# A change to a kernel

A Trainium2 kernel in raw Bass. Each change is traced through the code before it is run; then its result is given, and at the end why.

## The inputs

From the reference program:

~~~python
D_MODEL = 1024
BATCH = 1
SEQ = 512
DEPTH = 2
N_HEADS = 8
Q_LORA = 256
KV_LORA = 128
QK_NOPE = 64
QK_ROPE = 32
QK_DIM = QK_NOPE + QK_ROPE
V_DIM = 64
ATTN_WIDTH = N_HEADS * V_DIM
ROPE_THETA = 10000.0
Q_BLOCK = 128
D_SSM = 512
GROUP_CH = 16
N_GROUPS = D_SSM // GROUP_CH
STATE = 64
DT_MIN = 0.001
DT_MAX = 0.1
D_FF = ((8 * D_MODEL + 3 * 256 - 1) // (3 * 256)) * 256
IN_COLS = Q_LORA + KV_LORA + QK_ROPE + D_SSM + 2 * D_MODEL
EPS = 1e-6
kernel_name = "mla_s5_gated_hybrid_encoder"
_drawn_inputs = setup_inputs
def setup_inputs(seed: int = 0) -> dict:
    key = jax.random.key(seed)
    ks = jax.random.split(key, 32)
    def nrm(k, shape, fan_in):
        return jax.random.normal(k, shape, jnp.float32) * (fan_in ** -0.5)
    def gain(k, shape):
        return 1.0 + 0.02 * jax.random.normal(k, shape, jnp.float32)
    L = DEPTH
    n_idx = jnp.arange(STATE, dtype=jnp.float32)
    lam_re = -0.5 + 0.01 * jax.random.normal(ks[15], (L, 2, N_GROUPS, STATE), jnp.float32)
    lam_im = math.pi * n_idx + 0.01 * jax.random.normal(ks[16], (L, 2, N_GROUPS, STATE), jnp.float32)
    log_dt = jax.random.uniform(ks[17], (L, 2, N_GROUPS), jnp.float32,
                                minval=math.log(DT_MIN), maxval=math.log(DT_MAX))
    return {
        "x": jax.random.normal(ks[0], (BATCH, SEQ, D_MODEL), jnp.float32),
        "norm1_g": gain(ks[1], (L, D_MODEL)),
        "w_in": nrm(ks[2], (L, D_MODEL, IN_COLS), D_MODEL),
        "q_lat_g": gain(ks[3], (L, Q_LORA)),
        "w_uq": nrm(ks[4], (L, Q_LORA, N_HEADS * QK_DIM), Q_LORA),
        "kv_lat_g": gain(ks[5], (L, KV_LORA)),
        "w_uk": nrm(ks[6], (L, KV_LORA, N_HEADS * QK_NOPE), KV_LORA),
        "w_uv": nrm(ks[7], (L, KV_LORA, N_HEADS * V_DIM), KV_LORA),
        "q_norm_g": gain(ks[8], (L, QK_DIM)),
        "k_norm_g": gain(ks[9], (L, QK_DIM)),
        "w_attn_up": nrm(ks[10], (L, ATTN_WIDTH, D_MODEL), ATTN_WIDTH),
        "ssm_lam_re": lam_re,
        "ssm_lam_im": lam_im,
        "ssm_log_dt": log_dt,
        "ssm_b_re": nrm(ks[11], (L, 2, N_GROUPS, STATE, GROUP_CH), 2 * GROUP_CH),
        "ssm_b_im": nrm(ks[12], (L, 2, N_GROUPS, STATE, GROUP_CH), 2 * GROUP_CH),
        "ssm_c_re": nrm(ks[13], (L, 2, N_GROUPS, GROUP_CH, STATE), 2 * STATE),
        "ssm_c_im": nrm(ks[14], (L, 2, N_GROUPS, GROUP_CH, STATE), 2 * STATE),
        "ssm_d": jax.random.normal(ks[18], (L, D_SSM), jnp.float32),
        "w_glu": nrm(ks[19], (L, D_SSM, 2 * D_MODEL), D_SSM),
        "w_o": nrm(ks[20], (L, D_MODEL, D_MODEL), D_MODEL),
        "norm2_g": gain(ks[21], (L, D_MODEL)),
        "w_ffn_gate": nrm(ks[22], (L, D_MODEL, D_FF), D_MODEL),
        "w_ffn_up": nrm(ks[23], (L, D_MODEL, D_FF), D_MODEL),
        "w_ffn_down": nrm(ks[24], (L, D_FF, D_MODEL), D_FF),
    }
def setup_inputs(seed=0):
    import zlib
    import numpy as np
    out = dict(_drawn_inputs(seed))
    spreads = {}
    factors = {'norm1_g': 7.756,
     'q_lat_g': 8.0,
     'kv_lat_g': 8.0,
     'q_norm_g': 8.0,
     'k_norm_g': 8.0,
     'ssm_lam_re': 8.0,
     'ssm_b_re': 3.269,
     'ssm_b_im': 3.287,
     'ssm_c_re': 3.261,
     'ssm_c_im': 3.247,
     'norm2_g': 2.679}
    for name, (base, spread) in spreads.items():
        noise = np.random.default_rng([zlib.crc32(name.encode()), seed]).standard_normal(out[name].shape)
        drawn = base * np.exp(spread * noise) if base else spread * noise
        out[name] = jnp.asarray(drawn.astype(out[name].dtype))
    for name, factor in factors.items():
        out[name] = (out[name] * factor).astype(out[name].dtype)
    return out
~~~

## The kernel

This version passes the check below. Parts that the changes do not touch are left out, as marked.

~~~python
from contextlib import ExitStack
import numpy as np
import concourse.bass as bass
from concourse import mybir
ALU = mybir.AluOpType
ACT = mybir.ActivationFunctionType
AX = mybir.AxisListType
F32 = mybir.dt.float32
F32R = mybir.dt.float32r
P = 128
D_MODEL, SEQ, DEPTH = 1024, 512, 2
HEADS, QK, NOPE, ROPE, VD = 8, 96, 64, 32, 64
Q_LORA, KV_LORA = 256, 128
D_SSM, GCH, STATE = 512, 16, 64
D_FF = ((8 * D_MODEL + 3 * 256 - 1) // (3 * 256)) * 256
EPS = 1e-6
THETA = 10000.0
KT = D_MODEL // P
# ... lines 19 to 33 left out
HC = D_MODEL // 2
# ... lines 35 to 47 left out
HTOK = SEQ // 2
X2, X1, X3, X5, X6, X7, X4 = range(7)
PRODUCTS = {"P2": (0, 0, X2), "P1": (0, 1, X1), "P5": (1, 0, X5), "P6": (1, 1, X6), "P3": (2, 0, X3),
# ... lines 51 to 65 left out
for h in range(len(PARTS)):
    for q in range(first_of(h), last_of(h) + 1):
        for name in ("P2", "P1", "P5", "P4", "P6", "P3", "P7"):
# ... lines 69 to 95 left out
def build(nc, xT, stream, gcols, gqk, grows, dskip, params, cmat, rope, ident_in, out):
    with ExitStack() as ctx:
# ... lines 98 to 101 left out
        X = sb("X", [P, KT, SEQ])
        stage = sb("stage", [P, STAGES, 1024])
# ... lines 104 to 109 left out
        ones = sb("ones", [P, P])
        eps = sb("eps", [P, 1])
# ... lines 112 to 117 left out
        SS = sb("SS", [P, SEQ])
        RS = sb("RS", [P, SEQ])
# ... lines 120 to 185 left out
        S = r.take("S", [P, 2, C8, NCH])
# ... lines 187 to 189 left out
        Yt = SS
# ... lines 191 to 237 left out
        of = RS
# ... lines 239 to 245 left out
        rt = SS[:].rearrange("p (o t h q) -> p o t h q", o=4, t=TT, h=2)
# ... lines 247 to 262 left out
        part_sums = r.take("part_sums", [P, 2, 3, HTOK])
# ... lines 264 to 269 left out
        GX = r.take("GX", [P, 4, SEQ])
        XT = r.take("XT", [P, 2, 4, HTOK])
        r = Region(fast_at)
        XLr = r.take("XLr", [P, 6, 4, HTOK], F32R)
        sq1 = r.take("sq1", [P, 2, SEQ])
        wsum = r.take("wsum", [P, 4, QT])
        stage_more = r.take("stage_more", [P, 2, 1024])
        XH = nc.alloc_sbuf_tensor_at("XH", [P, 7, 4, HTOK], F32R, offset=gates_at)
        XL0 = nc.alloc_sbuf_tensor_at("XL0", [P, 4, HTOK], F32R, offset=gates_at + 7 * 4 * HTOK * 4)
# ... lines 279 to 282 left out
        def xl_of(o):
            return XL0 if o == X2 else XLr[:, o - 1]
# ... lines 285 to 289 left out
        ps = ctx.enter_context(nc.psum_tensor("ps", [P, 8, SEQ], F32))
# ... lines 291 to 306 left out
        stat_ready = sem("stat_ready")
        rms_ready = sem("rms_ready")
        rs_ready = sem("rs_ready")
# ... lines 310 to 373 left out
        xm_ready = sem("xm_ready")
        x2h_ready = sem("x2h_ready")
        x2_ready = sem("x2_ready")
# ... lines 377 to 399 left out
        s34_ready = sem("s34_ready")
        op_hi = [sem(f"op_hi{i}") for i in range(4)]
        op_lo = [sem(f"op_lo{i}") for i in range(4)]
# ... lines 403 to 410 left out
        gx_ready = sem("gx_ready")
        xb_hi = sem("xb_hi")
# ... lines 413 to 426 left out
        def _(sp):
            def raw(n):
                if n >= RAWS:
                    sp.wait_ge(slab_done, RING + n - RAWS + 1)
                sp.dma_start(raw_slab(n), stream[n]).then_inc(raw_loaded[n % RAWS], 16)
            def staged_slab(g):
                if g >= RAW + STAGES:
                    sp.wait_ge(wl_ready, g - STAGES + 1 - RAW)
                i = (g - RAW) % STAGES
                sp.dma_start(stage[:, i, :], stream[g]).then_inc(staged[i], 16)
            def store_cp(b):
                sp.wait_ge(cp_ready, b + 1)
                sp.dma_start(ctd_scr[0, b, :, 0:CPN], CPp[0][:]).then_inc(cp_stored, 16)
            def store_input_map(b):
                sp.wait_ge(inT_ready, 2 * b + 2)
                sp.dma_start(in_scr[0, b], input_map_of(0, b)[:].rearrange("p r c q -> p (r c q)"))\
                    .then_inc(in_stored[b % 2], 16)
            def store_taps(b):
                sp.wait_ge(k_ready, b + 1)
                for q in range(PG):
                    for gi in range(2):
# ... lines 448 to 450 left out
                        sp.dma_start(toep_scr[0, b, :, :, 2 * q + gi, :].rearrange("t c o -> c t o"), shifted)\
                            .then_inc(k_stored[b % 2], 16)
            def store_turns():
                sp.wait_ge(tr_ready, 1)
                for r in range(2):
                    at = CPN + r * C8 * NCH
                    sp.dma_start(ctd_scr[0, :, :, at:at + C8 * NCH].rearrange("b p q -> p b q"),
                                 TRa[0][:, r].rearrange("p (b c) k -> p b (c k)", b=BLOCKS)).then_inc(tr_stored, 16)
            def load_input(b):
                sp.wait_ge(in_stored[b], 16)
                sp.dma_start(InT[b][:].rearrange("p r c q -> p (r c q)"), in_scr[0, b]).then_inc(v_loaded[b], 16)
                sp.wait_ge(u_sent[b], 16)
                sp.dma_start(U[b][:].rearrange("p g k -> p (g k)"),
                             u_scr[b].rearrange("s (c g) k -> (s c) (g k)", g=BG)).then_inc(v_loaded[b], 16)
            def load_output(b):
                sp.wait_ge(cp_stored, 16 * (b + 1))
                sp.wait_ge(tr_stored, 32)
                sp.dma_start(CPTR[b][:], ctd_scr[0, b]).then_inc(ctd_loaded[b], 16)
            def load_taps(b):
                sp.dma_start(Toep[b][:].rearrange("p g o -> p (g o)"),
                             toep_scr[0, b].rearrange("t c g o -> (t c) (g o)")).then_inc(toep_loaded[b], 16)
            sp.dma_start(raw_slab(0)[:, 0:2 * P], stream[0, :, 0:2 * P]).then_inc(first_loaded, 16)
            for k in range(KT):
                sp.dma_start(X[:, k, :], xT[k]).then_inc(x_loaded[k], 16)
                if k == 0:
                    sp.dma_start(raw_slab(0)[:, 2 * P:], stream[0, :, 2 * P:]).then_inc(raw_loaded[0], 16)
                if k == 3:
                    sp.dma_start(par[0][:], params[0]).then_inc(par_loaded, 16)
# ... lines 479 to 481 left out
            for src, dst in ((ident_in, identm[:]), (dskip, dsk[:].rearrange("p a g -> p (a g)")), (rope, csb[:].rearrange("p a t h -> p (a t h)"))):
                sp.dma_start(dst, src).then_inc(const_loaded, 16)
            sp.dma_start(Call[0][:].rearrange("p b r c -> p (b r c)"), cmat[0]).then_inc(call_loaded, 16)
# ... lines 485 to 504 left out
            store_cp(3)
            staged_slab(RAW + 2)
            staged_slab(RAW + 3)
            sp.wait_ge(k_ps, BLOCKS)
            sp.wait_ge(cp_stored, 16 * BLOCKS)
            load_output(1)
            for i in range(2):
                sp.wait_ge(k_stored[i], 256)
            load_taps(1)
            for g in range(RAW + 4, LAST):
                staged_slab(g)
            def fast_slab(z):
                sp.dma_start(fast_stage(z), stream[LAST + z]).then_inc(fast_staged[z % 4], 16)
            def freed_by_pair(q, i):
                sp.wait_ge(s34_ready, q + 1)
                if i:
                    sp.wait_ge(op_lo[3], q + 1)
            for z in range(2):
                sp.wait_ge(wl_ready, LAST + z - STAGES + 1 - RAW)
                fast_slab(z)
            sp.wait_ge(slab_done, RING + SLABS * (DEPTH - 1) + S_GLU)
            for z in range(2, 4):
                fast_slab(z)
            for h in range(len(PARTS)):
                for q in range(first_of(h), last_of(h) + 1):
                    for i in range(2):
                        z = pair_slab(q) + i + 4
                        if z < FAST:
                            freed_by_pair(q, i)
                            fast_slab(z)
                for m in range(KT):
                    z = down_slab(h, m) + 4
                    if z < FAST:
                        sp.wait_ge(wl_ready, plain(h, m) + 1 - RAW)
                        fast_slab(z)
            for k in range(KT):
                sp.wait_ge(x_ready, KT * (DEPTH - 1) + k + 1)
                sp.dma_start(out[k], X[:, k, :]).then_inc(stored, 16)
            sp.wait_ge(stored, 16 * KT)
        @block.gpsimd
        def _(pool):
            pool.memset(ones[:], 1.0)
            pool.memset(eps[:], EPS)
# ... lines 548 to 629 left out
            for q in range(FB):
                s = fast_slot(3)
                pool.wait_ge(op_hi[3], q + 1)
                pool.tensor_tensor(wl[:, s, 0:QT], fast_stage(pair_slab(q) + 1)[:, QT:2 * QT],
                                   wh[:, s, 0:QT].bitcast(F32), ALU.subtract).then_inc(op_lo[3], 1)
        @block.scalar
        def _(act):
# ... lines 637 to 644 left out
            def normed_x(l, k):
# ... lines 646 to 649 left out
                copy(xgh[:, k, :], X[:, k, :], scale=gcol[:, GCOLS * l + k:GCOLS * l + k + 1]).then_inc(xh_ready, 1)
            def gain_slab(n):
# ... lines 652 to 656 left out
                for i in range(count):
                    part = raw_slab(n)[:, i * w:(i + 1) * w]
                    last = copy(part, part, scale=gcol[:, first + i:first + i + 1])
                last.then_inc(raw_ready, 1)
            def squared_x(l, k):
# ... lines 662 to 665 left out
                act.activation(sq[:, k % 2, :], X[:, k, :], ACT.Square).then_inc(xsq_ready, 1)
# ... lines 667 to 677 left out
            def trigs(l):
# ... lines 679 to 681 left out
                act.activation(rt_[:, 0, :], sm[:, 1, :], ACT.Exp, scale=float(CHUNK))
# ... lines 683 to 686 left out
            def scaled_gain(l):
                act.wait_ge(gain_loaded, 32 * l + 32)
                copy(gcol2[:, 0:1], gcol2[:, 0:1], scale=SM_SCALE)
# ... lines 690 to 759 left out
            def turned_latents(l, c):
                act.wait_ge(latT_ps, LC * l + c + 1)
                at = GCOLS * l + 2 * KT + c
                copy(latTh[:, c, :], ps[:, LAT_BANK[l][c], :], scale=gcol[:, at:at + 1]).then_inc(latTh_ready, 1)
# ... lines 764 to 785 left out
            for l in range(0, DEPTH):
# ... lines 787 to 802 left out
                act.wait_ge(stat_ready, 2 * l + 1)
                act.activation(RS[:], ps[:, 4, :], ACT.Sqrt, bias=eps[:], scale=1.0 / D_MODEL).then_inc(rms_ready, 1)
# ... lines 805 to 839 left out
                for t in range(TT):
                    copy(LZ[:, t, :], ps[:, 4 + t, 0:LAT], scale=rscol[:, t:t + 1]).then_inc(lat_copied, 1)
# ... lines 842 to 844 left out
                for t in range(TT):
                    act.activation(ps[:, 4 + t, 0:Q_LORA], LZ[:, t, 0:Q_LORA], ACT.Square, accum_out=lst[:, 0, t:t + 1])
                    act.activation(ps[:, 4 + t, Q_LORA:LC * P], LZ[:, t, Q_LORA:LC * P], ACT.Square,
                                   accum_out=lst[:, 1, t:t + 1])
                    act.activation(ps[:, 4 + t, LC * P:LAT], LZ[:, t, LC * P:LAT], ACT.Square,
                                   accum_out=kss[:, t:t + 1])
                act.drain()
                act.activation(lst[:, 0, :], lst[:, 0, :], ACT.Sqrt, bias=eps[:], scale=1.0 / Q_LORA)
                act.activation(lst[:, 1, :], lst[:, 1, :], ACT.Sqrt, bias=eps[:], scale=1.0 / KV_LORA).then_inc(lat_rms, 1)
# ... lines 854 to 937 left out
                def root(first, last):
                    act.wait_ge(qk_ss, PAIRS * l + last)
                    act.activation(ast[:, first:last], ast[:, first:last], ACT.Sqrt, bias=eps[:], scale=1.0 / QK).then_inc(qk_rms, 1)
# ... lines 941 to 949 left out
                def turned(hp, i):
# ... lines 951 to 953 left out
                    copy(qkTh[hp % 2][:, c, :], ps[0:QK, bank, :], scale=gcol2[:, c // 2:c // 2 + 1]).then_inc(qkTh_ready, 1)
# ... lines 955 to 976 left out
                def squared(i):
                    hp, t = i // TT, i % TT
                    act.activation(qks[1][:, t, :], ps[:, qkv_bank(i), 0:QKC], ACT.Square).then_inc(qk_sqa, 1)
                for i in range(3 * TT):
                    raw(i)
                    if i // TT == 1:
                        squared(i)
# ... lines 984 to 994 left out
                for a in range(STEPS + 2):
# ... lines 996 to 1004 left out
                    if a < STEPS:
# ... lines 1006 to 1011 left out
                        act.activation(prob[e][:], ps[:, a % 2, :], ACT.Exp, bias=nmx[:, e:e + 1],
# ... lines 1013 to 1054 left out
                if l + 1 < DEPTH:
                    for i in range(0, KT // 4):
                        for j in range(4):
                            m = 4 * i + j
                            split(l, S_WO + AHEAD + m)
                            act.wait_ge(xm_ready, KT * l + m + 5)
                            act.wait_ge(x2_ready, KT * l + m + 1)
                            copy(xg2h[:, m, :], X[:, m, :], scale=gcol[:, bass.ds(GCOLS * l + KT + m, 1)])
                            act.activation(sq[:, j % 2, :], X[:, m, :], ACT.Square).then_inc(x2h_ready, 1)
                    act.wait_ge(stat_ready, 2 * l + 2)
                    act.activation(RS[:], ps[:, 0, :], ACT.Sqrt, bias=eps[:], scale=1.0 / D_MODEL).then_inc(rms_ready, 1)
# ... lines 1066 to 1095 left out
            def high(i, q):
# ... lines 1097 to 1102 left out
                else:
                    act.wait_ge(prod_done, DONE[q - 1, ("P1", "P6", "P7", "P4")[i]])
# ... lines 1105 to 1115 left out
                    fast_loaded(pair_slab(q) + 1)
                    copy(o[:, 0:QT], fast_stage(pair_slab(q) + 1)[:, QT:2 * QT]).then_inc(op_hi[3], 1)
            def down_high(h, m):
                z, w = down_slab(h, m), 2 * PARTS[h][1] * P
                fast_loaded(z)
                if m < RING:
                    act.wait_ge(prod_done, DONE[last_of(h), ("P1", "P6", "P7", "P4")[m]])
                else:
                    act.wait_ge(slab_done, RING + plain(h, m - RING) + 1)
                copy(wh[:, fast_slot(m), 0:w], fast_stage(z)[:, 0:w]).then_inc(wh_ready, 1)
            def normed_t(j):
# ... lines 1127 to 1132 stand in the diff
                elif m == KT - AHEAD:
                    high(0, 0)
                elif m == KT - AHEAD + 1:
                    high(1, 0)
                if m and m % 2 == 0:
                    normed_t(m // 2 - 1)
                act.wait_ge(xm_ready, KT * l + m + 5)
                if m >= 4:
# ... lines 1141 to 1148 stand in the diff
                else:
# ... lines 1150 to 1155 stand in the diff
                    act.wait_ge(c11_done, q - 1)
                copy(part_sums[:, q % 2, 0, :], ps[:, 4 + q % 2, 0:HTOK]).then_inc(p_copied, 1)
            def five(q):
                act.wait_ge(prod_done, DONE[q, "P5"])
                if q >= 2:
                    act.wait_ge(c22_done, q - 1)
                copy(part_sums[:, q % 2, 1, :], ps[:, 6 + q % 2, 0:HTOK]).then_inc(five_copied, 1)
            def two(q):
                act.wait_ge(prod_done, DONE[q, "P6"])
                if q >= 2:
                    act.wait_ge(c22_done, q - 1)
                copy(part_sums[:, q % 2, 2, :], ps[:, 4 + q % 2, 0:HTOK], scale=-1.0).then_inc(two_copied, 1)
            def corner(q):
# ... lines 1169 to 1171 left out
                copy(tile[:, 1, 0:HTOK], ps[:, 4 + q % 2, 0:HTOK]).then_inc(c21_copied, 1)
            def finished(q):
                i, pair = q // 2, q // 2 - PARTS[part_of(q)][0]
                if q % 2 == 0:
                    act.wait_ge(gn_ready, FB * l + i + 1)
                    act.activation(act_[:, i % 2], act_[:, i % 2], ACT.Silu).then_inc(silu_ready, 1)
                else:
                    act.wait_ge(hid_ready, FB * l + i + 1)
                    copy(hid1h[:, 2 * pair:2 * pair + 2, :], up[:, i % 2]).then_inc(hidh_ready, 1)
            for h in range(len(PARTS)):
                first, last = first_of(h), last_of(h)
# ... lines 1183 to 1191 stand in the diff
                        down_high(h, 0)
                    five(q)
                    if q > first:
# ... lines 1195 to 1200 stand in the diff
                        down_high(h, 1)
                    if q > first:
                        finished(q - 1)
                down_high(h, 2)
                corner(last)
                down_high(h, 3)
                finished(last)
                for m in range(KT):
                    if m < RING:
                        down_high(h, m + RING)
                    elif h + 1 < len(PARTS) and m < RING + 2:
                        high(m - RING, last + 1)
        @block.vector
        def _(dve):
            tt, ts, stt, cp = dve.tensor_tensor, dve.tensor_scalar, dve.scalar_tensor_tensor, dve.tensor_copy
            MUL, ADD, SUB = ALU.mult, ALU.add, ALU.subtract
            def complex_product(o, a, b, t):
# ... lines 1218 to 1222 left out
                tt(o[0], o[0], t[0], SUB)
                return tt(o[1], o[1], t[1], ADD)
            for s, n in ((gate_free, 2), (up_free, 4), (glu_free, 2), (xm_ready, 4), (x2_ready, 2), (ffn_free, 2)):
                dve.sem_inc(s, n)
            tiles_done = 0
            def normed_x(l, k):
                dve.wait_ge(xh_ready, KT * l + k + 1)
                stt(xgl[:, k, :], X[:, k, :], gcol[:, GCOLS * l + k:GCOLS * l + k + 1], xgh[:, k, :].bitcast(F32), MUL, SUB)\
                    .then_inc(xl_ready, 1)
            def summed_x(l, k):
                dve.wait_ge(xsq_ready, KT * l + k + 1)
                if k == 0:
                    cp(SS[:], sq[:, 0, :]).then_inc(xg_ready, 1)
                else:
                    tt(SS[:], SS[:], sq[:, k % 2, :], ADD).then_inc(xg_ready, 1)
# ... lines 1238 to 1240 left out
            def angles(l):
# ... lines 1242 to 1249 left out
                ts(f(15, 2), f(13, 2), 1.0 / TWO_PI, MAGIC, MUL, ADD)
                dve.drain()
                ts(f(15, 2), f(15, 2), MAGIC, None, SUB)
                dve.drain()
                for c in (PI_A, PI_B, PI_C):
                    stt(f(13, 2), f(15, 2), -c, f(13, 2), MUL, ADD)
# ... lines 1256 to 1262 left out
                ts(f(5, 2), f(5, 2), TWO_PI / 4, None, ADD).then_inc(ang_ready, 1)
            def scales(l):
# ... lines 1265 to 1273 left out
                ts(f(19), f(17), 1.0, None, SUB)
                tt(f(20), f(20), f(21), ADD)
                dve.drain()
                dve.reciprocal(f(20), f(20))
# ... lines 1278 to 1282 left out
                tt(f(22), f(22), f(23), ADD)
                tt(f(24), f(24), f(25), SUB)
# ... lines 1285 to 1315 left out
            def input_powers(l, b, part):
                sh = [P, C8, CHUNK, GCH]
                cols = slice(C8 * b, C8 * b + C8)
# ... lines 1319 to 1332 left out
                else:
                    tt(o[0], o[0], t[0], SUB)
                    tt(o[1], o[1], t[1], ADD).then_inc(bpi_ready, 1)
# ... lines 1336 to 1361 left out
            def output_powers(l, b, part):
                cols = slice(C8 * b, C8 * b + C8)
# ... lines 1364 to 1375 left out
                else:
# ... lines 1377 to 1383 left out
                    tt(c0, c0, work[l][:, 0, :], SUB)
                    stt(c1, c1, -1.0, work[l][:, 1, :], MUL, SUB).then_inc(cp_ready, 1)
                dve.drain()
            def direct_taps(l, b):
# ... lines 1388 to 1394 left out
                tt(direct, direct, ps[:, 2:4, 0:GCH], ADD)
                dve.drain()
                tt(direct, direct, KD[:], ADD).then_inc(k_ready, 1)
# ... lines 1398 to 1424 left out
            for l in range(0, DEPTH):
# ... lines 1426 to 1440 left out
                dve.wait_ge(rms_ready, 2 * l + 1)
                dve.reciprocal(RS[:], RS[:]).then_inc(rs_ready, 1)
                dve.drain()
                for j in range(4):
# ... lines 1445 to 1447 left out
                    tt(uT[j % 2][:].rearrange("p s k -> p k s"), ps[:, j, :].rearrange("p (k s) -> p k s", s=CHUNK),
                       RS[:].rearrange("p (k s) -> p k s", s=CHUNK), MUL).then_inc(u_taken, 1)
# ... lines 1450 to 1460 left out
                def gate(g):
                    dve.wait_ge(slab_done, RING + SLABS * l + S_GATE + g + 1)
                    tt(gates[:, g, :], ps[:, gate_bank(l, g), :], RS[:], MUL).then_inc(gate_free, 1)
                def latents():
                    dve.wait_ge(lat_rms, l + 1)
                    dve.reciprocal(lst[:], lst[:])
# ... lines 1467 to 1477 left out
                    tt(KR[:, :, 0:HALF], krt[:, 0, :, :], krt[:, 1, :, :], SUB)
                    tt(KR[:, :, HALF:ROPE], krt[:, 2, :, :], krt[:, 3, :, :], ADD)
# ... lines 1480 to 1482 left out
                def states(b):
# ... lines 1484 to 1497 left out
                    tt(RV[:, 0, :], RV[:, 0, :], RT[:, 0, :], ADD)
                    tt(RV[:, 1, :], RV[:, 1, :], RT[:, 1, :], SUB)
                    dve.drain()
                    for r in range(2):
                        dve.tensor_tensor_scan(RT[:, r, :], dec[:].rearrange("p c k -> p (c k)"), RV[:, r, :], 0.0, MUL, ADD)
# ... lines 1503 to 1516 left out
                    for r, op in ((0, SUB), (1, ADD)):
# ... lines 1518 to 1522 left out
                def turned_latents(c):
                    dve.wait_ge(latTh_ready, LC * l + c + 1)
                    at = GCOLS * l + 2 * KT + c
                    stt(latTl[:, c, :], ps[:, LAT_BANK[l][c], :], gcol[:, at:at + 1], latTh[:, c, :].bitcast(F32), MUL, SUB)\
                        .then_inc(latT_ready, 1)
                def remainder(n):
# ... lines 1529 to 1531 left out
                    tt(wl[:, s, :], stage[:, (n - RAW) % STAGES, :], wh[:, s, :].bitcast(F32), SUB).then_inc(wl_ready, 1)
# ... lines 1533 to 1615 left out
                def sums(hp):
# ... lines 1617 to 1619 left out
                    dve.tensor_reduce(ast[:, hp, 0, :], q[:, :, 0:2 * QK].rearrange("p t (h q) -> p t h q", h=2),
                                      AX.X, ADD)
                    dve.tensor_reduce(ast[:, hp, 1, :], q[:, :, 2 * QK:QKC].rearrange("p t (h q) -> p t h q", h=2),
                                      AX.X, ADD)
                    dve.drain()
                    k2 = ast[:, hp, 1, :].rearrange("p (t h) -> p t h", h=2)
                    tt(k2, k2, kss[:, :, None].broadcast_to([P, TT, 2]), ADD).then_inc(qk_ss, 1)
                def inverse(first, last):
                    dve.wait_ge(qk_rms, 3 * l + first + 1)
                    dve.reciprocal(ast[:, first:last], ast[:, first:last]).then_inc(qk_inv, 1)
# ... lines 1630 to 1636 left out
                def turned(hp, i):
# ... lines 1638 to 1640 left out
                    stt(qkTl[hp % 2][:, c, :], ps[0:QK, bank, :], gcol2[:, c // 2:c // 2 + 1],
                        qkTh[hp % 2][:, c, :].bitcast(F32), MUL, SUB).then_inc(qkT_ready, 1)
                def added(hp, h):
                    n = PAIRS * l + hp
                    half = slice(h * VD, (h + 1) * VD)
# ... lines 1646 to 1648 left out
                    tt(of[half, :], ps[half, 4 + h, :], oth[half, :], ADD).then_inc(o_added, 1)
# ... lines 1650 to 1653 left out
                def output(hp):
                    dve.wait_ge(oh_ready, PAIRS * l + hp + 1)
                    tt(oTl[:, hp, :], of[:], oTh[:, hp, :].bitcast(F32), SUB).then_inc(o_ready, 1)
# ... lines 1657 to 1666 left out
                for a in range(STEPS + 2):
                    hp, u = a // UNITS, a % UNITS
                    at = STEPS * l + a
                    if a < STEPS:
                        e = a % DEEP
                        dve.wait_ge(score_ps, at + 1)
                        dve.reduce_max(nmx[:, e:e + 1], ps[:, a % 2, :], AX.X, negate=True).then_inc(max_ready, 1)
# ... lines 1674 to 1681 left out
                    if a and u == 0:
                        dve.wait_ge(exp_ready, at)
                        dve.reciprocal(prc[:, (hp - 1) % 2, :], psm[:, (hp - 1) % 2, :]).then_inc(prc_ready, 1)
                    if 2 <= a < STEPS + 2:
                        v = a - 2
                        o = (slice(None), v // 2 % 2, slice(None), slice(v % 2 * P, (v % 2 + 1) * P))
                        dve.wait_ge(pTh_ready, at - 1)
                        tt(pTl[o], ps[:, 2 + v % 2, :].rearrange("p (t q) -> p t q", q=P),
                           pTh[o].bitcast(F32), SUB).then_inc(pT_ready, 1)
# ... lines 1691 to 1696 left out
                def gelu_split(i):
                    dve.wait_ge(gelu_ready, BLOCKS * l + i + 1)
                    tt(gyl[:, i, :], gel[:, i % 2, :], gyh[:, i, :].bitcast(F32), SUB).then_inc(gy_ready, 1)
# ... lines 1700 to 1708 left out
                for i in range(0, KT // 4):
                    for j in range(4):
# ... lines 1711 to 1718 left out
                        tt(mx, mx, gates[:, m, :], ADD)
# ... lines 1720 to 1722 left out
                        tt(mixl[:, m, :], mx, mixh[:, m, :].bitcast(F32), SUB).then_inc(mix_ready, 1)
                if l + 1 < DEPTH:
                    dve.memset(SS[:], 0.0)
                    for i in range(0, KT // 4):
                        for j in range(4):
                            m = 4 * i + j
                            dve.wait_ge(slab_done, RING + SLABS * l + S_WO + 1 + m)
                            tt(X[:, m, :], X[:, m, :], ps[:, j, :], ADD).then_inc(xm_ready, 1)
                            dve.drain()
                            dve.wait_ge(x2h_ready, KT * l + m + 1)
                            stt(xg2l[:, m, :], X[:, m, :], gcol[:, bass.ds(GCOLS * l + KT + m, 1)], xg2h[:, m, :].bitcast(F32), MUL, SUB)
                            tt(SS[:], SS[:], sq[:, j % 2, :], ADD).then_inc(x2_ready, 1)
                    dve.wait_ge(rms_ready, 2 * l + 2)
                    dve.reciprocal(RS[:], RS[:]).then_inc(rs_ready, 1)
                    dve.drain()
                    for h, (first, count) in enumerate(HALVES):
                        for k in range(count):
# ... lines 1740 to 1742 left out
                            tt(act1[:, b, :], ps[:, 4 + 2 * b, :], RS[:], MUL).then_inc(gn_ready, 1)
                            dve.wait_ge(slab_done, RING + SLABS * l + S_HALF[h] + 2 * k + 2)
                            tt(act2[:], ps[:, 5 + 2 * b, :], RS[:], MUL).then_inc(ffn_free, 1)
# ... lines 1746 to 1750 left out
                            tt(hidl[:, k, :], hid[:, b, :], hidh[:, k, :].bitcast(F32), SUB).then_inc(hidl_ready, 1)
                            if l + 1 < DEPTH:
                                prepare(l + 1, (count + KT) * h + k)
                        for m in range(KT):
# ... lines 1755 to 1759 left out
                            last = tt(X[:, m, :], X[:, m, :], ps[:, m % 2, :], ADD)
# ... lines 1761 to 1768 left out
            def sums_first(q):
                a, b = fast_stage(pair_slab(q)), fast_stage(pair_slab(q) + 1)
                fast_loaded(pair_slab(q))
                fast_loaded(pair_slab(q) + 1)
                dve.drain()
                tt(wsum[:, 0, :], b[:, 0:QT], b[:, QT:2 * QT], ADD)
                dve.drain()
                tt(wsum[:, 1, :], wsum[:, 0, :], a[:, QT:2 * QT], ADD).then_inc(s12_ready, 1)
            def sums_last(q):
                a, b = fast_stage(pair_slab(q)), fast_stage(pair_slab(q) + 1)
                tt(wsum[:, 3, :], a[:, QT:2 * QT], b[:, 0:QT], ADD)
                dve.drain()
                tt(wsum[:, 2, :], wsum[:, 1, :], a[:, 0:QT], ADD).then_inc(s34_ready, 1)
            def low(i, q):
                s = fast_slot(i)
                source = (fast_stage(pair_slab(q)), wsum[:, 0:2, :].rearrange("p i c -> p (i c)"),
                          wsum[:, 2:4, :].rearrange("p i c -> p (i c)"))[i]
                dve.wait_ge(op_hi[i], q + 1)
                tt(wl[:, s, :], source, wh[:, s, :].bitcast(F32), SUB).then_inc(op_lo[i], 1)
            def down_low(h, m):
                s, w = fast_slot(m), 2 * PARTS[h][1] * P
                dve.wait_ge(wh_ready, plain(h, m) + 1 - RAW)
                tt(wl[:, s, 0:w], fast_stage(down_slab(h, m))[:, 0:w], wh[:, s, 0:w].bitcast(F32), SUB).then_inc(wl_ready, 1)
            def normed_t(j):
# ... lines 1793 to 1829 stand in the diff
                dve.wait_ge(p_copied, q + 1)
                dve.wait_ge(prod_done, DONE[q, "P2"])
                tt(tile_of(q)[:, 0, 0:HTOK], ps[:, 2 + q % 2, 0:HTOK], part_sums[:, q % 2, 0, :], SUB).then_inc(c11_done, 1)
            def other_sums(q):
                dve.wait_ge(prod_done, DONE[q, "P3"])
                dve.wait_ge(two_copied, q + 1)
                tt(tile_of(q)[:, 0, HTOK:SEQ], part_sums[:, q % 2, 2, :], ps[:, 6 + q % 2, 0:HTOK], SUB)
                dve.wait_ge(prod_done, DONE[q, "P7"])
                dve.wait_ge(five_copied, q + 1)
                tt(tile_of(q)[:, 1, HTOK:SEQ], part_sums[:, q % 2, 1, :], ps[:, 4 + q % 2, 0:HTOK], ADD).then_inc(c22_done, 1)
            def scaled(q):
                i = q // 2
                dve.wait_ge(c21_copied, q + 1)
                dve.drain()
                if q % 2 == 0:
                    tt(act_[:, i % 2], act_[:, i % 2], RS[:, None, :].broadcast_to([P, 2, SEQ]), MUL).then_inc(gn_ready, 1)
                else:
                    dve.wait_ge(silu_ready, FB * l + i + 1)
                    tt(up[:, i % 2], up[:, i % 2], act_[:, i % 2], MUL).then_inc(hid_ready, 1)
            def rest(q):
                i, pair = q // 2, q // 2 - PARTS[part_of(q)][0]
                dve.wait_ge(hidh_ready, FB * l + i + 1)
                tt(hid1l[:, 2 * pair:2 * pair + 2, :], up[:, i % 2], hid1h[:, 2 * pair:2 * pair + 2, :].bitcast(F32), SUB)\
                    .then_inc(hidl_ready, 1)
            for h in range(len(PARTS)):
                first, last = first_of(h), last_of(h)
                for q in range(first, last + 1):
                    if q > first:
                        other_sums(q - 1)
                    low(2, q)
# ... lines 1860 to 1868 stand in the diff
                    else:
                        down_low(h, 0)
                    if q > first:
                        scaled(q - 1)
                    if q < last:
# ... lines 1874 to 1879 stand in the diff
                down_low(h, 2)
                scaled(last)
                down_low(h, 3)
                rest(last)
                for m in range(KT):
                    if h + 1 < len(PARTS) and m == RING:
                        sums_first(last + 1)
                    dve.wait_ge(slab_done, RING + plain(h, m) + 1)
                    tt(scaled_down[:, m % 2, :], ps[:, m % 2, :], RS[:], MUL).then_inc(down_read, 1)
                    dve.drain()
                    added = tt(X[:, m, :], X[:, m, :], scaled_down[:, m % 2, :], ADD)
# ... lines 1891 to 1894 left out
                    elif h + 1 < len(PARTS):
                        if m == RING:
                            low(0, last + 1)
                            sums_last(last + 1)
# ... lines 1899 to 1902 left out
        def _(pe):
# ... lines 1904 to 1918 left out
            def taps(l, b):
# ... lines 1920 to 1923 left out
                for d in range(2):
                    for r in range(2):
                        for q in range(PG):
                            for gi in range(2):
                                h = slice(gi * STATE, (gi + 1) * STATE)
# ... lines 1929 to 1945 left out
            for l in range(0, DEPTH):
# ... lines 1947 to 1951 left out
                def projected(o, n, k, start, stop):
                    if l == 0 and n < RAW:
                        return pe.matmul(o, raw_slab(n)[:, k * P:(k + 1) * P], X[:, k, :], start=start, stop=stop)
                    return products(o, weight(l, n, k * P, P), (xgh[:, k, :], xgl[:, k, :]), start, stop)
                for j in range(4):
# ... lines 1957 to 1971 left out
                    if j == 1:
                        pe.wait_ge(xg_ready, KT * l + KT)
                        pe.wait_ge(const_set, 1)
                        pe.matmul(ps[:, 4, :], ones[:], SS[:], start=True, stop=True).then_inc(stat_ready, 1)
                pe.wait_ge(rs_ready, 2 * l + 1)
                pe.wait_ge(const_loaded, 48)
                pe.wait_ge(u_taken, 4 * l + 1)
                for t in range(TT):
                    last = pe.transpose(ps[:, 0, t * P:(t + 1) * P], RS[:, t * P:(t + 1) * P], ident)
                last.then_inc(rcol_ps, 1)
                pe.wait_ge(rms_ready, 2 * l + 1)
                for j in range(4):
                    ready(S_LAT + j)
                    for t in range(TT):
                        tok = slice(t * P, (t + 1) * P)
                        for c in range(2):
                            k = 2 * j + c
                            if l == 0:
                                last = pe.matmul(ps[:, 4 + t, 0:LAT], X[:, k, tok],
# ... lines 1991 to 2023 left out
                def outputs(b):
# ... lines 2025 to 2035 left out
                    for q in range(PG):
                        for d in range(2):
                            at = (1 - d) * GCH
                            for r in range(2):
                                for gi in range(2):
                                    h = slice(gi * STATE, (gi + 1) * STATE)
# ... lines 2042 to 2122 left out
                def qkv_tile(hp, t):
# ... lines 2124 to 2136 left out
                    tok = slice(t * P, (t + 1) * P)
# ... lines 2138 to 2169 left out
                for a in range(STEPS + 4):
# ... lines 2171 to 2173 left out
                    if a < STEPS:
                        h, tok = u // TT, slice((u % TT) * P, (u % TT + 1) * P)
# ... lines 2176 to 2215 left out
                    if a >= 5 and a % 2:
                        m = (a - 5) // 2
                        pair, h, tok = m // 4, m % 4 // 2, slice(m % 2 * 2 * P, (m % 2 + 1) * 2 * P)
# ... lines 2219 to 2262 left out
                for j in range(2):
                    ready(S_WO + j)
                    pe.wait_ge(xm_ready, KT * l + j + 1)
# ... lines 2266 to 2269 left out
                for j in range(2, KT):
                    ready(S_WO + j)
                    pe.wait_ge(xm_ready, KT * l + j + 1)
# ... lines 2273 to 2275 left out
                if l + 1 < DEPTH:
                    for h, (first, count) in enumerate(HALVES):
                        for b in range(count):
                            for j in range(2):
# ... lines 2280 to 2282 left out
                                for k in range(KT):
                                    if n == S_FFN:
                                        pe.wait_ge(x2_ready, KT * l + k + 3)
# ... lines 2286 to 2288 left out
                                if n == S_FFN:
                                    pe.matmul(ps[:, 0, :], ones[:], SS[:], start=True, stop=True).then_inc(stat_ready, 1)
                            if l + 1 < DEPTH:
                                prepare(l + 1, (count + KT) * h + b)
                        for m in range(KT):
                            if h == 0 and m == 0:
                                pe.wait_ge(rms_ready, 2 * l + 2)
# ... lines 2296 to 2315 left out
            def steps(q, name, ks):
                i, half, o = PRODUCTS[name]
                bank = {"P2": 2, "P5": 6, "P3": 6}.get(name, 4) + q % 2
                s = fast_slot(i)
                for k in ks:
                    if q == 0:
                        pe.wait_ge(xt_ready if o in (X4, X5, X6, X7) else xb_ready, k + 1)
                    at = slice(half * QT + k * P, half * QT + (k + 1) * P)
                    last = products(ps[:, bank, 0:HTOK], (wh[:, s, at], wl[:, s, at]), (XH[:, o, k, :], xl_of(o)[:, k, :]),
                                    k == 0 and name in ("P2", "P1", "P5"),
                                    k == 3, name not in ("P2", "P1", "P5"))
                return last
            def opening(q, name):
                pe.wait_ge(op_lo[PRODUCTS[name][0]], q + 1)
                if q >= 2 and name == "P2":
                    pe.wait_ge(c11_done, q - 1)
                elif q >= 2 and name == "P1":
                    pe.wait_ge(c21_copied, q - 1)
                elif q >= 2 and name == "P5":
                    pe.wait_ge(c22_done, q - 1)
            def corner(q):
                pe.wait_ge(op_lo[3], q + 1)
                pe.wait_ge(c22_done, q + 1)
                steps(q, "P4", range(4)).then_inc(prod_done, 1)
            def down_steps(h, m, ks):
                count, s = 2 * PARTS[h][1], fast_slot(m)
                if 0 in ks:
                    pe.wait_ge(wl_ready, plain(h, m) + 1 - RAW)
                    if KT * h + m >= 2:
                        pe.wait_ge(down_read, KT * h + m - 1)
                for k in ks:
                    pe.wait_ge(hidl_ready, FB * l + PARTS[h][0] + k // 2 + 1)
                    last = products(ps[:, m % 2, :], (wh[:, s, k * P:(k + 1) * P], wl[:, s, k * P:(k + 1) * P]),
                                    (hid1h[:, k, :], hid1l[:, k, :]), k == 0, k == count - 1)
                return last
            l = DEPTH - 1
            for h in range(len(PARTS)):
                first, last = first_of(h), last_of(h)
# ... lines 2354 to 2369 stand in the diff
                            steps(q, name, range(4)).then_inc(prod_done, 1)
                    if q > first:
# ... lines 2372 to 2377 stand in the diff
                    pe.wait_ge(two_copied, q + 1)
                    steps(q, "P7", range(4)).then_inc(prod_done, 1)
                if h == 0:
                    pe.wait_ge(rms_ready, 2 * l + 2)
                down_steps(h, 0, range(2))
                corner(last)
                down_steps(h, 0, range(2, count - 2))
                down_steps(h, 1, range(count - 2))
                for m in range(2):
                    down_steps(h, m, range(count - 2, count)).then_inc(slab_done, 1)
                for m in range(2, KT):
                    down_steps(h, m, range(count)).then_inc(slab_done, 1)
def lay_out(x, norm1_g, w_in, q_lat_g, w_uq, kv_lat_g, w_uk, w_uv, q_norm_g, k_norm_g,
# ... lines 2391 to 2401 left out
    w_u = w_in[:, :, LAT:LAT + D_SSM].reshape(L, D_MODEL, BLOCKS, BG, GCH).transpose(0, 1, 2, 4, 3)
    put(S_U, 4, cols(w_u.reshape(L, D_MODEL, D_SSM), P))
# ... lines 2404 to 2409 left out
    w_glu = w_glu.reshape(L, BLOCKS, BG, GCH, 2 * D_MODEL).transpose(0, 1, 3, 2, 4).reshape(L, D_SSM, 2 * D_MODEL)
    glu = np.concatenate([cols(w_glu[:, :, :D_MODEL], P), cols(w_glu[:, :, D_MODEL:], P)], -1)
# ... lines 2412 to 2419 left out
    for q in range(FB):
        w = gate_up[-1, :, q % 2].reshape(FB, P, KT, P)
        one, other = w[q // 2 * 2], w[q // 2 * 2 + 1]
        blocks = (one[:, 1::2], one[:, 0::2], other[:, 0::2], other[:, 1::2])
# ... lines 2424 to 2434 left out
    gqk = np.concatenate([rows[:, :, :NOPE], np.ones((L, 2, ROPE), np.float32)], -1).transpose(0, 2, 1)
# ... lines 2436 to 2453 left out
def kernel(**inputs):
# ... lines 2455 to 2466 left out
    return r.results[0]["out_x"].reshape(D_MODEL, SEQ).T.reshape(1, SEQ, D_MODEL)
~~~

## The check

Each version is built for the chip and then run in the instruction-level simulator with its race detector on. The run must end, and the outputs must be finite and agree with the reference within bounds. A version can fail by a data race, a semaphore race, a deadlock, NaN or inf, wrong values, a read of memory that it has not written, or a refusal by the build. The simulator fills memory that was never written with NaN and refuses most reads of bytes that still belong to an earlier tile.

## Change 1, to the kernel above

~~~diff
--- before.py
+++ after.py
@@ -1127,6 +1127,9 @@
                 act.wait_ge(xt_sum, j + 1)
                 copy(XH[:, X5:X4 + 1, j, :], XT[:, j % 2]).then_inc(xt_hi, 1)
             l = DEPTH - 1
+            def squared(m):
+                act.wait_ge(x2_ready, KT * l + m + 1)
+                act.activation(sq1[:, m % 2, :], X[:, m, :], ACT.Square).then_inc(x2h_ready, 1)
             for m in range(KT):
                 if m < KT - AHEAD:
                     split(l, S_WO + AHEAD + m)
@@ -1141,8 +1144,8 @@
                     act.wait_ge(xt_ready, m // 2 - 1)
                 copy(GX[:, m % 4, :], X[:, m, :], scale=gcol[:, GCOLS * l + KT + m:GCOLS * l + KT + m + 1])\
                     .then_inc(gx_ready, 1)
-                act.wait_ge(x2_ready, KT * l + m + 1)
-                act.activation(sq1[:, m % 2, :], X[:, m, :], ACT.Square).then_inc(x2h_ready, 1)
+                if m < KT - 1:
+                    squared(m)
                 act.drain()
                 if m % 2 == 0:
                     copy(XH[:, X1, m // 2, :], GX[:, m % 4, 0:HTOK], scale=-1.0).then_inc(xb_hi, 1)
@@ -1150,6 +1153,7 @@
                     copy(XH[:, X2, m // 2, :], GX[:, m % 4, 0:HTOK])
                     copy(XH[:, X3, m // 2, :], GX[:, m % 4, HTOK:SEQ], scale=-1.0).then_inc(xb_hi, 1)
             normed_t(KT // 2 - 1)
+            squared(KT - 1)
             def first_copied(q):
                 act.wait_ge(prod_done, DONE[q, "P1"])
                 if q >= 2:
@@ -1183,9 +1187,6 @@
                 for q in range(first, last + 1):
                     high(2, q)
                     first_copied(q)
-                    if q == 0:
-                        act.wait_ge(stat_ready, 2 * l + 2)
-                        act.activation(RS[:], ps[:, 0, :], ACT.Sqrt, bias=eps[:], scale=1.0 / D_MODEL).then_inc(rms_ready, 1)
                     if q < last:
                         high(0, q + 1)
                     else:
@@ -1195,6 +1196,9 @@
                         corner(q - 1)
                     high(3, q)
                     two(q)
+                    if q == 0:
+                        act.wait_ge(stat_ready, 2 * l + 2)
+                        act.activation(RS[:], ps[:, 0, :], ACT.Sqrt, bias=eps[:], scale=1.0 / D_MODEL).then_inc(rms_ready, 1)
                     if q < last:
                         high(1, q + 1)
                     else:
@@ -1793,37 +1797,44 @@
                 dve.wait_ge(xt_hi, j + 1)
                 tt(XLr[:, X5 - 1:X4, j, :], XT[:, j % 2], XH[:, X5:X4 + 1, j, :].bitcast(F32), SUB).then_inc(xt_ready, 1)
             l = DEPTH - 1
+            def square_added(m):
+                dve.wait_ge(x2h_ready, KT * l + m + 1)
+                tt(SS[:], SS[:], sq1[:, m % 2, :], ADD).then_inc(x2_ready, 1)
             dve.memset(SS[:], 0.0)
             for m in range(KT):
+                if m == 4:
+                    sums_first(0)
+                if m == 5:
+                    sums_last(0)
                 if m == KT - 2:
-                    sums_first(0)
                     low(0, 0)
                 if m == KT - 1:
-                    sums_last(0)
                     low(1, 0)
                 dve.wait_ge(slab_done, RING + SLABS * l + S_WO + 1 + m)
                 tt(X[:, m, :], X[:, m, :], ps[:, m % 4, :], ADD).then_inc(xm_ready, 1)
                 dve.drain()
                 if m and m % 2 == 0:
                     normed_t(m // 2 - 1)
-                dve.wait_ge(x2h_ready, KT * l + m + 1)
-                tt(SS[:], SS[:], sq1[:, m % 2, :], ADD).then_inc(x2_ready, 1)
-                if m % 2:
-                    j, e, o = m // 2, (m - 1) % 4, m % 4
-                    one, two = slice(0, HTOK), slice(HTOK, SEQ)
-                    xt = XT[:, j % 2]
-                    dve.wait_ge(gx_ready, m + 1)
+                if m < KT - 1:
+                    square_added(m)
+                j, e, o = m // 2, m // 2 * 2 % 4, m // 2 * 2 % 4 + 1
+                one, two = slice(0, HTOK), slice(HTOK, SEQ)
+                xt = XT[:, j % 2]
+                dve.wait_ge(gx_ready, m + 1)
+                if m % 2 == 0:
                     tt(xt[:, X5 - X5, :], GX[:, e, two], GX[:, e, one], SUB)
+                    dve.wait_ge(xb_hi, 2 * j + 1)
+                    stt(xl_of(X1)[:, j, :], GX[:, e, one], -1.0, XH[:, X1, j, :].bitcast(F32), MUL, SUB)
+                else:
                     tt(xt[:, X7 - X5, :], GX[:, e, two], GX[:, o, two], SUB)
-                    dve.drain()
                     tt(xt[:, X6 - X5, :], GX[:, o, two], xt[:, X5 - X5, :], SUB)
                     dve.drain()
                     tt(xt[:, X4 - X5, :], GX[:, o, one], xt[:, X6 - X5, :], SUB).then_inc(xt_sum, 1)
                     dve.wait_ge(xb_hi, 2 * j + 2)
-                    stt(xl_of(X1)[:, j, :], GX[:, e, one], -1.0, XH[:, X1, j, :].bitcast(F32), MUL, SUB)
                     tt(xl_of(X2)[:, j, :], GX[:, o, one], XH[:, X2, j, :].bitcast(F32), SUB)
                     stt(xl_of(X3)[:, j, :], GX[:, o, two], -1.0, XH[:, X3, j, :].bitcast(F32), MUL, SUB).then_inc(xb_ready, 1)
             normed_t(KT // 2 - 1)
+            square_added(KT - 1)
             def tile_of(q):
                 return (act_, up)[q % 2][:, q // 2 % 2]
             def first_sum(q):
@@ -1860,9 +1871,6 @@
                     if q < last:
                         sums_first(q + 1)
                     first_sum(q)
-                    if q == 0:
-                        dve.wait_ge(rms_ready, 2 * l + 2)
-                        dve.reciprocal(RS[:], RS[:]).then_inc(rs_ready, 1)
                     if q < last:
                         low(0, q + 1)
                         sums_last(q + 1)
@@ -1874,6 +1882,9 @@
                         low(1, q + 1)
                     else:
                         down_low(h, 1)
+                    if q == 0:
+                        dve.wait_ge(rms_ready, 2 * l + 2)
+                        dve.reciprocal(RS[:], RS[:]).then_inc(rs_ready, 1)
                     if q > first and q % 2 == 0:
                         rest(q - 1)
                 other_sums(last)
@@ -2354,16 +2365,13 @@
                 count = 2 * PARTS[h][1]
                 for q in range(first, last + 1):
                     if q == 0:
-                        pe.wait_ge(xm_ready, KT * l + 4 + KT)
-                        for k in range(3):
-                            for name in ("P2", "P1", "P5"):
-                                if k == 0:
-                                    opening(q, name)
-                                steps(q, name, (k,))
+                        for name in ("P1", "P5", "P2"):
+                            if name == "P2":
+                                pe.wait_ge(xm_ready, KT * l + 3 + KT)
+                            opening(q, name)
+                            steps(q, name, range(3))
                         for name in ("P2", "P1", "P5"):
                             steps(q, name, (3,)).then_inc(prod_done, 1)
-                        pe.wait_ge(x2_ready, KT * l + KT + 2)
-                        pe.matmul(ps[:, 0, :], ones[:], SS[:], start=True, stop=True).then_inc(stat_ready, 1)
                     else:
                         for name in ("P2", "P1", "P5"):
                             opening(q, name)
@@ -2372,6 +2380,9 @@
                         corner(q - 1)
                     pe.wait_ge(p_copied, q + 1)
                     steps(q, "P6", range(4)).then_inc(prod_done, 1)
+                    if q == 0:
+                        pe.wait_ge(x2_ready, KT * l + KT + 2)
+                        pe.matmul(ps[:, 0, :], ones[:], SS[:], start=True, stop=True).then_inc(stat_ready, 1)
                     pe.wait_ge(five_copied, q + 1)
                     pe.wait_ge(op_lo[2], q + 1)
                     steps(q, "P3", range(4)).then_inc(prod_done, 1)
~~~

### Trace

1. Hunks in order.
- ACT: `squared(m)` is named; m=7 moves out of the loop to after `normed_t(3)` (`sq1`, `x2h_ready`, `x2_ready`).
- ACT: the Sqrt of bank 0 into `RS` moves from after `first_copied(0)` to after `two(0)`.
- DVE: `sums_first(0)` moves from m=6 to m=4, and `sums_last(0)` from m=7 to m=5 (`wsum`, `s12_ready`, `s34_ready`, fast stage slabs 0 and 1). `low(0, 0)` stays at m=6 and `low(1, 0)` at m=7.
- DVE: the work on `GX`, `XT` and `XLr` is divided between even and odd m, one drain goes, and the last square add moves.
- DVE: the reciprocal of `RS` moves to after `low(1, 1)`.
- PE: q=0 runs P1, P5, P2 for k 0..2 with `xm_ready` at KT*l+11 in place of 12; the ones matmul into bank 0 moves after P6.

2. Square chain. `x2_ready` starts at 2. ACT's `squared(0)` waits for 8l+1 and passes. `squared(4)` waits for 8l+5, met by adds 0..2. `squared(7)` waits for 8l+8, met by adds 0..5, so add 5 has read `sq1[:, 1]` before it is rewritten. PE waits for 8l+10 = 2+8 adds. The drain after each X add separates successive `SS` writes; for add 7 the drains inside m=7 do so. No cycle: at m=7 ACT needs `xt_sum` 4, which DVE issues before its own `square_added(7)`.

3. GX and XT, first trip. At m=0, DVE waits for `gx_ready` 1, writes XT X5, waits for `xb_hi` 1 and writes the X1 low part. At m=1, X7 is written, then X6 reads X5. Is X5 visible without the removed drain? The `dve.drain()` after the X add of m=1 lies between. X6 to X4 still has a drain.

4. Middle trip, m=4. ACT rewrites GX slot 0 after `xt_ready` 1, which DVE gives in `normed_t(0)` at m=2, after all GX reads of j=0. DVE writes `XT[:, 0]` at m=4 after its `normed_t(1)`, which waited for `xt_hi` 2, so ACT's read of j=0 is over. At m=7, `xb_hi` 8 equals eight increments. Sound.

5. PE at q=0. Does P2's bank 2 still hold an unread W_O result? Bank 2 belongs to m=2 and m=6; the add of m=6 raises `xm_ready` to 8l+4+7 = 8l+11, exactly the new wait. P1 (bank 4) waits for `op_lo[1]`, raised at DVE m=7; P5 uses bank 6 and the same operand. W_O results lie in banks 0..3. The three closing k=3 steps keep the order P2, P1, P5, so the `DONE` counts are unchanged there.

6. Statistics. The bank 0 matmul waits for all square adds, hence for the X adds of m=4 and m=7. P6 needs `p_copied`, given by `first_copied(0)`. ACT's `two(0)` needs only P6 and then waits for `stat_ready`, issued right after P6. DVE's `low(1, 1)` needs `high(1, 1)`, which stands after the Sqrt, and the Sqrt needs nothing from that point of DVE. `scaled(0)` comes at q=1, after the reciprocal, with a drain. PE's down step into bank 0 waits for `rms_ready`. Closed.

7. Early `sums_first(0)`: can it wait for slabs not yet loaded? SP waits for `wl_ready` of slab LAST+z-STAGES, whose ACT split happens at an m that depends on AHEAD. STAGES and AHEAD stand in left-out lines. A cycle there depends on their values and is left open.

8. Early `sums_last(0)`: who consumes `s34_ready`? SP's `freed_by_pair(q, i)` does `sp.wait_ge(s34_ready, q + 1)`, and only for i=1 also `op_lo[3]`. For q=0, i=0, z = pair_slab(0)+4, and `fast_slab(z)` sends `stream[LAST + z]` into `fast_stage(z)`. The completion semaphores go by `z % 4` and every refill is offset by 4, so this is the buffer of slab pair_slab(0), called `a` in the sums.

9. Who reads `a`? `sums_first(0)`, `sums_last(0)`, and `low(0, 0)`, whose source is `fast_stage(pair_slab(0))` for i=0. In the old order DVE ran sums_first and low(0,0) at m=6 and sums_last at m=7. DVE is a strict FIFO by the Trainium skill's TensorE page (queue depths), and `low(0, 0)` stood before the increment of `s34_ready`; it had also waited for `op_hi[0]`, so ACT's high copy was done. One semaphore therefore covered every reader.

10. New order by m: m=4 sums_first, m=5 sums_last with `s34_ready` = 1, m=6 `low(0, 0)`. Between the increment and that read, DVE still has the X add of m=5, the square add, the XT work, and the wait for `op_hi[0]`. SP at `s34_ready` = 1 has only the issues of z=0..3 behind it; z=2 and 3 need `slab_done` up to S_GLU, passed before W_O ends. Is there another wait for z=4? `freed_by_pair(0, 0)` holds only the one line, since `if i:` is false. So the DMA into slab 0's buffer and `low(0, 0)`'s read of it are unordered.

11. Could the DMA be held some other way? DVE at m=6 does not wait again on that load, and nothing goes from `op_lo[0]` to SP in the printed code. `high(0, 0)` on ACT, at m = KT - AHEAD, reads the same slab for its high part. Whether it precedes DVE's m=5 depends on AHEAD, but DVE's low read is unprotected for any value. Later pairs keep the safe order: `low(0, q + 1)` precedes `sums_last(q + 1)`, in the loop and between parts at m == RING. Only pair 0 is broken.

12. Consequence: slab z=4 overwrites slab 0 while `tt(wl[:, s, :], source, ...)` is still to read it. That is a DMA write against a DVE read with no ordering edge, which a race detector reports whatever the data. Left to run, the low part would be the new weights minus the old high part, grossly wrong.

13. Weighing: the square chain, GX reuse, banks and `RS` moves close on their waits. The unprovable point is the load wait of step 7, which would be a deadlock for some left-out constants and would then come before the race. The missing order on slab 0's buffer follows from printed lines alone. The forecast is a data race between SP's refill at z=4 and `low(0, 0)`.

Verdict before the run: it fails with a data race (chance of passing: 4 in 100).

### Result

The version failed with a data race.

~~~text
RaceCondition: Single-core race (core 0)
WRITE(stage) without proper synchronization with prior op READ(stage) which is Activation instruction #908, but this WRITE is only synchronized with Activation instructions through #907. The current op is SDMA packets on HWDGE queue of SP (qSPDynamicHW) engines 0,1,2,3,4,5,6,7,8,9,10,11,12,13,14,15 (#214 on engine 0).
Prior Instruction I-3264 : ACT Activation wait:S[fast_staged0]>=16 out=[dt.float32r@wh_set+2048:[[4096, 128], [1, 1024]]] in=[dt.float32@stage_set:[[2048, 128], [1, 1024]], 0, 1, 0] func=ActivationFunctionType.Copy  update:S[op_hi0]++1
Current Instruction I-546 :  SP DMACopy wait:S[s34_ready]>=1 out=[dt.float32@stage_set:[[2048, 128], [1, 1024]]] in=[dt.float32@in_stream_set+21757952:[[1024, 128], [1, 1024]]] queue=qSPDynamicHW mode=Copy oob_is_err=True cce_op=AluOpType.bypass single_packet=False ant_dge_precooked=True  update:S[fast_staged0]+=16
~~~

## Trying a fix

Step 10 found it; step 11 supplies the reader in the message. ACT #908 (I-3264, `op_hi0`) is `high(0, 0)`, and I-546 is SP's z=4 refill, released by `s34_ready` at 1. Waiting on `op_lo[0]` covers both readers and keeps the early sums.

~~~diff
--- before.py
+++ after.py
@@ -518,6 +518,5 @@
             def freed_by_pair(q, i):
                 sp.wait_ge(s34_ready, q + 1)
-                if i:
-                    sp.wait_ge(op_lo[3], q + 1)
+                sp.wait_ge(op_lo[3 if i else 0], q + 1)
             for z in range(2):
                 sp.wait_ge(wl_ready, LAST + z - STAGES + 1 - RAW)
~~~

`low(0, q)` waits for `op_hi[0]` before it raises `op_lo[0]`, so the refill follows both the ACT and DVE reads; `s34_ready` still covers the sums. No cycle appears: `low(0, 0)` needs only slabs already loaded, and later pairs raise `op_lo[0]` before `s34_ready`. Its increments all come from DVE in order, so the count is safe. A fault hidden behind the first remains possible, chiefly in the reordered statistics. Chance of passing: 88 in 100.

The patched version passed the check.

The check passed, and the race on the slab is cured; the patched version was not run on a chip. Both early sums stay. Part of the refill's earlier start is given up: for pair 0 it now waits for DVE's m=6, where change 1 released it at m=5 and the kernel above at m=7. Later pairs raise `op_lo[0]` before `s34_ready`, so they gain no real order. The lines of `high` for i=0 are left out, but the message shows the copy itself: it waits for `fast_staged0` at 16, reads the slab and raises `op_hi0`, the semaphore for which `low(0, 0)` waits.

## Why change 1 failed

The deciding rule comes from the code: a refill needs waits that between them follow every reader of the slab, on every engine. Before the change, the order of `low(0, 0)` ahead of `sums_last(0)` on DVE supplied it. The Trainium skill's DMA page says that DMA engines do not wait on semaphores; the issuing sequencer's wait is the gate. A chip could therefore overwrite the weights before they are read.

The trace in hindsight. The forecast was right, and steps 8 to 10 decided it. The check reported the ACT copy rather than DVE's read; both had lost their order before the refill.

Step 9's list, "`sums_first(0)`, `sums_last(0)`, and `low(0, 0)`", omits a reader of `a`: the high copy, which the step mentions further on and step 11 names. Step 2's "at m=7 ACT needs `xt_sum` 4" misplaces the wait; it is in `normed_t(KT // 2 - 1)`, after the loop. Step 5's "P1 (bank 4) waits for `op_lo[1]`" and its "same operand" for P5 are false: `PRODUCTS` gives P1 operand 0, so `opening` waits for `op_lo[0]`, raised at DVE m=6, and P5 waits for `op_lo[1]`. The bank argument stands, since W_O results lie in banks 0..3.

Step 8 inferred the shared buffer from the `z % 4` semaphores, `fast_stage` being left out; the message bears it out. Step 7's open doubt is settled: the patched version keeps the early sums and does not deadlock. Step 12's "old high part" supposes that ACT's copy came first; the message shows that the copy had no order before the refill either, so the high part could hold new weights too.

To carry over. When the instruction that raises a buffer-free semaphore is moved earlier, or a reader of the buffer later, list every reader of that buffer on every engine, including those ordered only through another wait on the raising engine's queue, and check that each still precedes the increment, or that the refill also waits for something that follows that reader, as the patch does with `op_lo[0]`.
